# A change to a kernel

A Trainium2 kernel in raw Bass. Each change is traced through the code before it is run; then its result is given, and at the end why.

## The inputs

From the reference program:

~~~python
D_MODEL = 1024
BATCH = 1
SEQ = 256
DEPTH = 2
PLE_DIM = 256
D_FF = 2816
D_RNN = D_MODEL
RNN_BLOCKS = 16
RNN_BW = D_RNN // RNN_BLOCKS
CONV_W = 4
RG_C = 8.0
N_HEADS = 8
HEAD_DIM = 128
D_ATTN = N_HEADS * HEAD_DIM
Q_BLOCK = 128
N_IN = 2 * D_RNN + 3 * D_ATTN + N_HEADS + 2 * D_MODEL
EPS = 1e-6
GRID_W = 64
CTX_LEN = 256
CONV_WIDTH = 31
CONV_PAD = (CONV_WIDTH - 1) // 2
N_Q_HEADS = 16
N_KV_HEADS = 4
HEAD_DIM_2 = 64
WINDOW = 128
BLOCK = 128
ROPE_BASE = 10000.0
NORM_EPS = 1e-6
N_MOD = 9
N_CONV_LAYERS = (DEPTH + 1) // 2
N_ATTN_LAYERS = DEPTH // 2
Q_DIM = N_Q_HEADS * HEAD_DIM_2
KV_DIM = N_KV_HEADS * HEAD_DIM_2
_drawn_inputs = setup_inputs
def setup_inputs(seed=0):
    out = dict(first_inputs(seed))
    for name, value in second_inputs(seed + 1).items():
        if name != "x":
            out[name + "_2"] = value
    return out
def setup_inputs(seed=0):
    import zlib
    import numpy as np
    out = dict(_drawn_inputs(seed))
    spreads = {}
    factors = {'merge_b': 8.0,
     'rg_ba': 24.613,
     'rg_bx': 8.0,
     'q_norm': 5.802,
     'k_norm': 6.455,
     'ple_norm': 4.62,
     'ple_b_gate': 8.0,
     'conv_pw1_b_2': 8.0,
     'conv_dw_b_2': 5.441,
     'conv_ln_g_2': 2.688,
     'conv_ln_b_2': 7.131,
     'conv_pw2_b_2': 4.57,
     'attn_sink_2': 8.0}
    for name, (base, spread) in spreads.items():
        noise = np.random.default_rng([zlib.crc32(name.encode()), seed]).standard_normal(out[name].shape)
        drawn = base * np.exp(spread * noise) if base else spread * noise
        out[name] = __import__('jax').numpy.asarray(drawn.astype(out[name].dtype))
    for name, factor in factors.items():
        out[name] = (out[name] * factor).astype(out[name].dtype)
    return out
~~~

## The kernel

This version passes the check below. Parts that the changes do not touch are left out, as marked.

~~~python
import numpy as np
import concourse.bass as bass
from concourse import mybir
F32 = mybir.dt.float32
F32R = mybir.dt.float32r
ALU = mybir.AluOpType
ACT = mybir.ActivationFunctionType
AX_X = mybir.AxisListType.X
P = 128
T = 256
D = 1024
C = D // P
# ... lines 13 to 16 left out
HEADS = 8
# ... lines 18 to 85 left out
class Unit:
    def __init__(self, k):
        self.k = k
        self.par = k % 2
        self.raw = RAW_OF_UNIT.get(k, 0)
        self.slot = self.raw % 4
    def later(self, by):
        return Unit(self.k + by)
    def last(self):
        return self.k >= K2_END
    def depth(self):
        if self.k < K_SECOND and self.k % K_LAYER >= K_PLE:
            return C if (self.k % K_LAYER - K_PLE) % 2 == 0 else PLE // P
        for first in FFN_STARTS:
            if first + FFN_UNITS - 4 <= self.k < first + FFN_UNITS:
                return GROUPS[2]
        return C
    def raw_full(self):
        return 32 * (self.raw // 4 + 1)
    def split_free(self, t):
        return 2 * self.k + t + 5
    def hi_done(self, t):
        return 2 * self.k + t + 1
    def lo_done(self, t):
        return 2 * self.k + t + 9
    def mm_done(self, t):
        return 2 * self.k + t + 9
    def banks_free(self):
        return self.k // 2 + 1
    def read_out(self):
        return self.k // 2 + 2
# ... lines 117 to 140 left out
CO_IDENT, CO_LOW, CO_UP, CO_PICK, CO_SUM, CO_N = 0, 128, 256, 384, 424, 432
RO_COS, RO_SIN, RO_ROT, RO_DUP, RO_N = 0, 256, 512, 640, 896
def shape_constants():
    co = np.zeros((P, CO_N), np.float32)
    i = np.arange(P)
    co[:, CO_IDENT:CO_IDENT + P] = np.eye(P)
    co[:, CO_LOW:CO_LOW + P] = np.where(i[None, :] <= i[:, None], 0.0, NEG)
    co[:, CO_UP:CO_UP + P] = np.where(i[None, :] >= i[:, None], 0.0, NEG)
    for j in range(4):
        for r in range(2 * BATCH):
            co[32 * j + r, CO_SUM + r] = 1.0
    co[:, CO_PICK + 7] = 1.0
# ... lines 153 to 168 left out
    return co, ro
def build(nc, A, out):
# ... lines 171 to 179 left out
    with ctx:
        XX = sb("XX", [P, 2, C, T])
        Xx, Xc = XX[:, 0], XX[:, 1]
        Hh = sb("Hh", [P, 2, C, T], F32R)
# ... lines 184 to 225 left out
        co = sb("co", [P, CO_N])
# ... lines 227 to 230 left out
        ones = sb("ones", [P, P])
# ... lines 232 to 234 left out
        gain0 = sb("gain0", [P, C])
# ... lines 236 to 238 left out
        picks = sb("picks", [P, P], F32R)
        both_picks = sb("both_picks", [P, HEADS], F32R)
        eps, fb = half[:, R_LAYER:R_LAYER + 2], cur[0:HEADS, R_LAYER:R_LAYER + 2]
        assert off[0] <= nc.sbuf_usable_end, (off[0], nc.sbuf_usable_end)
        ident, low, up = (co[:, a:a + P] for a in (CO_IDENT, CO_LOW, CO_UP))
        u_rows = nc.dram_tensor("u_rows", (2, P, 2, T + 2 * PAD), F32).ap()
        prow = Gb[:].rearrange("p c t -> p (c t)")[:, 0:PAR_TILES * P].rearrange("p (n f) -> p n f", f=P)
        xtok = Qb[:].rearrange("p c t -> p (c t)").rearrange("p (n d) -> p n d", n=2)
# ... lines 247 to 262 left out
        dneg = tt_r[:, :, 384:512]
        dhigh, dlow = dneg[0:HEADS], dneg[32:32 + HEADS]
        scores = Tt[:, 0, 0:384]
        probsT = Tt[:, 1, 0:384]
        ps = ctx.enter_context(nc.psum_tensor("ps", [P, 8, 512], F32))
        def sem(name):
            return ctx.enter_context(nc.semaphore(name))
# ... lines 270 to 276 stand in the diff
        sqa_done, sqm_done = sem("sqa_done"), sem("sqm_done")
        gain_in, uh_done, u_there, r_there, a_done, ple_tanh = (
            sem(n) for n in ("gain_in", "uh_done", "u_there", "r_there", "a_done", "ple_tanh"))
        rs_done, rb_done = sem("rs_done"), sem("rb_done")
        sq_done, ss_done, std_done, hp_done, hh_done, h_done = (
            sem(n) for n in ("sq_done", "ss_done", "std_done", "hp_done", "hh_done", "h_done"))
        mixp_done, mixh_done = sem("mixp_done"), sem("mixh_done")
        final_done = sem("final_done")
        ctx_sq, ctx_added, ctx_ss, ctx_std, ctx_root, sqg_done, sqg_mm, r9_there = (
            sem(n) for n in ("ctx_sq", "ctx_added", "ctx_ss", "ctx_std", "ctx_root", "sqg_done", "sqg_mm", "r9_there"))
        tanh_done, fh_done, f_done = sem("tanh_done"), sem("fh_done"), sem("f_done")
        cur_there, wgate_in, wf_in, rg_mm, rg_tanh, la_done, rg_exp, keep_done, root_done = (
            sem(n) for n in ("cur_there", "wgate_in", "wf_in", "rg_mm", "rg_tanh", "la_done", "rg_exp",
                             "keep_done", "root_done"))
        gelu_sq, gelu_arg, gelu_tanh = sem("gelu_sq"), sem("gelu_arg"), sem("gelu_tanh")
        qk_sq, qk_ss, qk_std = sem("qk_sq"), sem("qk_ss"), sem("qk_std")
        f_mm, f_in, f_abs = sem("f_mm"), sem("f_in"), sem("f_abs")
        y_done, yh_done, ya_done = sem("y_done"), sem("yh_done"), sem("ya_done")
        wfh_done, wfs_there, low_there, rq_there, dneg_there, bc_done, qkn_done, s_done, nmax_done, exp_done, pn_done, tr_done, pt_done, pv_done, oh_done, \
            o_done = (sem(n) for n in ("wfh_done", "wfs_there", "low_there", "rq_there", "dneg_there", "bc_done", "qkn_done", "s_done", "nmax_done", "exp_done",
                                       "pn_done", "tr_done", "pt_done", "pv_done", "oh_done", "o_done"))
        r_done = sem("r_done")
        mp_done, mh_done, m_done = sem("mp_done"), sem("mh_done"), sem("m_done")
        p_in, p_turned, pth_done, p_there = (
            sem(n) for n in ("p_in", "p_turned", "pth_done", "p_there"))
        mod_added, half_added, sqh_done = sem("mod_added"), sem("half_added"), sem("sqh_done")
        mod_mm, mod_copied, mod_turned, mod_kept, ro_in = (
            sem(n) for n in ("mod_mm", "mod_copied", "mod_turned", "mod_kept", "ro_in"))
        u_done, taps4_mm, blocks_there, dw_mm = (sem(n) for n in ("u_done", "taps4_mm", "blocks_there", "dw_mm"))
        u_written = sem("u_written")
        shifted_in = [sem(f"shifted_in{i}") for i in range(2)]
        shifted_in_act = [sem(f"shifted_in_act{i}") for i in range(2)]
        cv_done, mu_mm, cen_done, csq_done, var_mm, mean_there, var_there, mb_done, cstd_done, z_done, zt_done, zp_done, zh_done, z_there = (
            sem(n) for n in ("cv_done", "mu_mm", "cen_done", "csq_done", "var_mm", "mean_there", "var_there", "mb_done", "cstd_done",
                             "z_done", "zt_done", "zp_done", "zh_done", "z_there"))
        rot_mm, rot_done, dup_mm, dup_done, sink_mm, sink_done = (
            sem(n) for n in ("rot_mm", "rot_done", "dup_mm", "dup_done", "sink_mm", "sink_done"))
        r2_done = sem("r2_done")
        s2_done, nm2_done, e2_done, pn2_done, tr2_done, pt2_done, pv2_done, oh2_done, o2_done = (
            sem(n) for n in ("s2_done", "nm2_done", "e2_done", "pn2_done", "tr2_done", "pt2_done", "pv2_done",
                             "oh2_done", "o2_done"))
        out_mm, out_copied, stored = sem("out_mm"), sem("out_copied"), sem("stored")
# ... lines 319 to 322 left out
        def two(ap):
            return ap.rearrange("p (s n) -> p s n", s=2)
# ... lines 325 to 352 left out
        def unscaled(norm):
            return (Hh, Hl) if norm % 4 == 3 else (Fh, Fl)
        def inverse_root(norm):
            return Rr[:, T:2 * T] if norm % 4 == 3 else Ss[:, T:2 * T]
        def gain_of(norm):
            if norm == 0:
                return lambda kc: gain0[:, kc:kc + 1]
            r = (R_FFN1, R_MIX, R_FFN2, R_PLE)[norm % 4]
            return lambda kc: par[:, norm // 4, r + kc:r + kc + 1]
        def head_row(what, h):
            return 32 * (2 * what + h % 2) + h // 2
        mod_rows = Rr[:, T:2 * T]
# ... lines 365 to 380 stand in the diff
                                (R_PLE, "ple_norm"), (R_PLEB, "ple_b_gate"), (R_QN, "q_norm"), (R_KN, "k_norm")):
                    rows_of_layers(0, r, A[name].rearrange("l (c p) -> c l p", p=P))
                rows_of_layers(0, R_CONV, A["conv_w"].rearrange("l k (c p) -> (k c) l p", p=P))
                for r, src in ((R_FINAL, A["final_norm"]), (R_PW1B, A["conv_pw1_b_2"][0]), (R_DWB, A["conv_dw_b_2"][0]),
                               (R_LNG, A["conv_ln_g_2"][0]), (R_LNB, A["conv_ln_b_2"][0]), (R_PW2B, A["conv_pw2_b_2"][0]),
                               (R_FING, A["final_g_2"]), (R_C, A["c_2"][0]), (R_CCTX, A["c_ctx_2"])):
                    row(2, r, src.rearrange("(c p) -> c p", p=P))
                row(2, R_NORM, A["norm_g_2"].rearrange("l n (c p) -> (l n c) p", p=P))
                row(3, 0, A["conv_dw_w_2"][0, 0:16].rearrange("k (c p) -> (k c) p", p=P))
                row(4, 0, A["conv_dw_w_2"][0, 16:TAPS].rearrange("k (c p) -> (k c) p", p=P))
                rows_of_layers(5, 0, A["ada_b_2"].rearrange("l (c p) -> c l p", p=P))
                with nc.allow_non_contiguous_dma(reason="sixteen values"):
                    sp.dma_start(fb, A["f_b"].rearrange("l h -> h l")).then_inc(small_in, 16)
                sp.dma_start(tiny[0:1, 48:64], A["attn_sink_2"]).then_inc(small_in, 16)
            def wait_for_slot(u):
# ... lines 396 to 398 left out
                if i is None:
                    sp.wait_ge(lo_done, Unit(k).lo_done(1))
                elif i in ADDED:
                    sp.wait_ge(mod_added, ADDED[i] + 1)
                else:
                    sp.wait_ge(mod_mm, i + 1)
            def load_members(k, before_member=None):
                for m, i in enumerate(i for i, place in enumerate(LOADED_AFTER) if place == k):
# ... lines 407 to 409 left out
                    rows = A["ada_w_2"][u.l].rearrange("(c p) n -> p c n", p=P)
                    wait_for_slot(u)
                    for h in (0, 1) if i in ADDED else (1, 0):
                        a = h * (C // 2)
                        sp.dma_start(raw[:, u.slot, a:a + C // 2, :],
                                     rows[:, a:a + C // 2, 256 * u.index:256 * u.index + 256]).then_inc(raw_full[u.slot], 16)
            def load_pair(u, halves):
                wait_for_slot(u)
# ... lines 418 to 423 stand in the diff
                wait_for_slot(u)
                for h in (1, 0):
                    a, n = h * (kc // 2), kc // 2
                    sp.dma_start(raw[:, u.slot, a:a + n, :], rows[:, k0 + a:k0 + a + n, col:col + 256]) \
                        .then_inc(raw_full[u.slot], 16)
                load_members(u.k, before_member)
            def load_ffn(k, w_in, w_out):
# ... lines 431 to 440 left out
            for l in range(DEPTH):
                load_ffn(l * K_LAYER, A["ffn1_w_in"][l], A["ffn1_w_out"][l])
                sp.wait_ge(zeroed, 1)
                sp.wait_ge(rg_mm, l * C + 1)
                for g, name in enumerate(("rg_wa", "rg_wx")):
                    blocks = A[name][l].rearrange("(j e) c d -> e c j d", e=2)
                    for e in range(2):
                        sl = slice(RNN_BW * e, RNN_BW * (e + 1))
                        sp.dma_start(wgate[sl, g, :, sl], blocks[e]).then_inc(wgate_in, 16)
                sp.wait_ge(f_mm, l + 1)
                with nc.allow_non_contiguous_dma(reason="eight columns"):
                    sp.dma_start(wf[:], A["w_in"][l].rearrange("(c p) n -> p c n", p=P)[:, :, 5 * D:5 * D + HEADS]) \
                        .then_inc(wf_in, 16)
                w_in = A["w_in"][l]
# ... lines 455 to 469 left out
                for j in range(4):
                    load_cols(Unit(k + M_RNN + j), A["w_rnn_out"][l], 256 * j)
                for j in range(4):
                    load_cols(Unit(k + M_ATT + j), A["w_attn_out"][l], 256 * j)
                for j in range(4):
                    load_cols(Unit(k + M_WO + j), A["w_o"][l], 256 * j)
                sp.wait_ge(pv_done, l * HEADS + HEADS)
                sp.dma_start(ptok, A["p"][l, 0].rearrange("(n p) d -> p n d", p=P)).then_inc(p_in, 16)
                if l == DEPTH - 1:
                    sp.wait_ge(s_done, DEPTH * HEADS)
                    sp.dma_start(ctok, A["ctx_2"][0].rearrange("(n p) d -> p n d", p=P)).then_inc(tok_in, 16)
                load_ffn(l * K_LAYER + K_FFN2, A["ffn2_w_in"][l], A["ffn2_w_out"][l])
                k = l * K_LAYER + K_PLE
                for j in range(4):
                    load_cols(Unit(k + 2 * j), A["ple_w_gate"][l], 256 * j)
                    load_cols(Unit(k + 2 * j + 1), A["ple_w_proj"][l], 256 * j, PLE // P)
            sp.wait_ge(rg_mm, DEPTH * C + 1)
            sp.dma_start(ro[:], A["ro"]).then_inc(ro_in, 16)
            load_ffn(K_SECOND, A["ffn1_wi_2"][0], A["ffn1_wo_2"][0])
            pw1 = A["conv_pw1_w_2"][0].rearrange("(c p) (h n) -> p c h n", p=P, h=2)
            pw2 = A["conv_pw2_w_2"][0]
            def spread_taps(j):
                if j >= 2:
                    sp.wait_ge(dw_mm, j - 1)
                sp.wait_ge(u_done, j + 1)
                sp.dma_start(u_rows[j % 2], upad[:, j % 2]).then_inc(u_written, 16)
                sp.wait_ge(u_written, 16 * (j + 1))
                for r in range(2):
                    sp.dma_start(shifted_row(j % 2, r), u_shifted(j % 2, r)).then_inc(shifted_in[j % 2], 16)
# ... lines 499 to 511 left out
            load_ffn(K2_FFN2, A["ffn2_wi_2"][0], A["ffn2_wo_2"][0])
            load_ffn(K2_L1, A["ffn1_wi_2"][1], A["ffn1_wo_2"][1])
            for i, j in enumerate((4, 5, 0, 1, 2, 3)):
                load_cols(Unit(K2_KV + i), A["attn_w_qkv_2"][0], 256 * j)
            for j in range(4):
                load_cols(Unit(K2_WO + j), A["attn_w_o_2"][0], 256 * j)
            load_ffn(K2_FFN4, A["ffn2_wi_2"][1], A["ffn2_wo_2"][1])
            for n in range(2):
                sp.wait_ge(out_copied, 2 * (n + 1))
                sp.dma_start(out[0, n * P:(n + 1) * P, :], otok[:, n, :]).then_inc(stored, 16)
            sp.wait_ge(stored, 32)
        @block.gpsimd
        def _(pool):
            nc.gpsimd.memset(cs[:], 0.0).then_inc(cs_zeroed, 1)
            nc.gpsimd.memset(wgate[:], 0.0).then_inc(zeroed, 1)
        @block.tensor
        def _(pe):
# ... lines 529 to 537 stand in the diff
                w = slice(P * t, P * t + P)
                o = out_of(u, t, n)
                nc.tensor.matmul(o, wh[:, u.par, kc, w], xh(kc), start=(kc == 0), stop=False)
                nc.tensor.matmul(o, wh[:, u.par, kc, w], xl(kc), start=False, stop=False)
                return nc.tensor.matmul(o, wl[:, u.par, kc, w], xh(kc), start=False, stop=(kc == kc_n - 1))
            def value_products(u, kc):
                for t in range(4):
                    tok = slice((t % 2) * P, (t % 2) * P + P)
                    o = ps[:, 2 * u.par + t // 2, (t % 2) * T:(t % 2 + 1) * T]
                    nc.tensor.matmul(o, Hh[:, t // 2, kc, tok], wh[:, u.par, kc, :], start=(kc == 0 and t % 2 == 0), stop=False,
# ... lines 548 to 550 left out
                    mm = nc.tensor.matmul(o, Hh[:, t // 2, kc, tok], wl[:, u.par, kc, :], start=False, stop=(kc == C - 1),
# ... lines 552 to 606 left out
            def sum_rows(b, ap, n, start, stop):
                for g in range(4):
                    mm = nc.tensor.matmul(ps[32 * g:32 * g + 32, b, 0:n // 4], ones[:, 0:32], quarter(ap, g, n),
# ... lines 610 to 632 left out
            def spread_row(b, s, at):
                for g in range(4):
                    one_row = ident[:, 32 * g:32 * g + 1].to_broadcast([P, P])
# ... lines 636 to 638 left out
            def spread_roots(b, count, n):
                pe.wait_ge(rs_done, count)
                for g in range(4):
                    one_row = ident[:, 32 * g:32 * g + 1].to_broadcast([P, P])
# ... lines 643 to 660 left out
            def sum_modulation(b):
                pe.wait_ge(mod_added, ModUnit(b, BATCH - 1).added())
                pe.wait_ge(mod_kept, b)
                for s in range(2):
                    for m in range(BATCH):
                        r = 2 * m + s
                        mm = nc.tensor.matmul(ps[32 * m:32 * m + 32, 5, 0:256], co[:, CO_PICK + 7 - r:CO_PICK + 39 - r],
                                              sums_at(b)[:, m, s, :], start=(s == 0), stop=(s == 1))
                mm.then_inc(mod_mm, BATCH)
            def turn_modulation(b):
# ... lines 671 to 673 left out
                for t in range(2):
                    mm = nc.tensor.matmul(ps[:, 5, T + 2 * BATCH * t:T + 2 * BATCH * (t + 1)],
                                          mod_rows[:, P * t:P * (t + 1)], co[:, CO_SUM:CO_SUM + 2 * BATCH],
# ... lines 677 to 686 left out
            def turn_patch(l):
                pe.wait_ge(p_in, l * 16 + 16)
                for i in range(4):
                    mm = nc.tensor.transpose(ps[:, 7, i * P:(i + 1) * P], ptok[:, i % 2, (i // 2) * P:(i // 2 + 1) * P],
                                             ident)
# ... lines 692 to 694 left out
            def norm_between(norm, sums_at=4, spread_at=7):
# ... lines 696 to 700 left out
                def spread_norm():
                    if norm in (0, 4):
                        keep_busy(6, 8 if norm == 0 else 5)
                    spread_roots(4, number(norm), T)
                return {sums_at: last_sum, spread_at: spread_norm}
            def ffn(k, fi, hn, n, after, next_stage=None, norm=None):
                for g, units in groups_of(k):
                    held = GROUPS[g]
                    for j, (kind, i, u) in enumerate(units):
                        if kind == "G" and norm is None and g == 0 and i < 2:
                            if i == 0:
                                def last_member():
                                    modulation(BATCH_AT[K_SECOND], (3,))
                                two_units(u, part(Hh, n), part(Hl, n), n, h_ready(hn), 2,
# ... lines 715 to 725 left out
                        elif kind == "G":
                            linear(u, part(Hh, n), part(Hl, n), n)
                        else:
                            done = fi * FC + g * 8
                            def ready(kc, done=done):
                                pe.wait_ge(f_done, done + (kc + 1))
                            linear(u, part(Fh, n), part(Fl, n), n, held, ready if i == 0 else None)
                        if g == 2 and kind == "O" and i >= 1 and summed_on_pe(after):
                            sum_squares(after, i - 1)
                        if u.k == 1:
# ... lines 736 to 742 stand in the diff
                        if u.k == CTX_SUM_AT:
                            pe.wait_ge(ctx_added, 1)
                            for t in range(2):
                                mm = sum_rows(6, Gb[:, t:t + 1, :], T, t == 0, t == 1)
                            mm.then_inc(ctx_ss, 1)
                        if u.k in P_TURN_AT:
                            pe.wait_ge(turned_out, 8 if u.k > K_LAYER else 4)
# ... lines 750 to 758 left out
                if next_stage is None:
                    sums(after, False, n)
                    keep_busy(6, 5)
                    sums(after, True, n)
                    keep_busy(6, 3)
                    spread_roots(4, number(after), n)
                else:
                    norm_sums(after, n, next_stage)
            def turn_tokens(src, bank0, which):
                for b in which:
                    for i in range(4):
# ... lines 770 to 779 stand in the diff
                for i, n in enumerate(PAR_ROWS):
                    mm = nc.tensor.transpose(ps[:, 5 + i // 4, (i % 4) * P:(i % 4) * P + n], prow[0:n, i, :],
                                             ident[0:n, 0:n])
                mm.then_inc(turned, 1)
                pe.wait_ge(small_in, 32)
                nc.tensor.matmul(ps[:, 7, 0:QH], ones[0:1, :], tiny[0:1, 48:64], start=True, stop=True) \
                    .then_inc(sink_mm, 1)
            for l in range(DEPTH):
# ... lines 788 to 793 left out
                for m in range(3, M_QK):
                    linear(Unit(k + m), part(Hh, T), part(Hl, T), T, ready=h_ready(l) if m == 3 else None)
# ... lines 796 to 798 left out
                    for kc in range(C):
                        nc.tensor.matmul(ps[0:HEADS, 4, 0:T], wfs[:, 0, kc, :], Hh[:, 0, kc, :], start=(kc == 0), stop=False)
                        nc.tensor.matmul(ps[0:HEADS, 4, 0:T], wfs[:, 0, kc, :], Hl[:, 0, kc, :], start=False, stop=False)
                        mm = nc.tensor.matmul(ps[0:HEADS, 4, 0:T], wfs[:, 1, kc, :], Hh[:, 0, kc, :], start=False,
                                              stop=(kc == C - 1))
                    mm.then_inc(f_mm, 1)
                def qk_sums(hp):
                    pe.wait_ge(qk_sq, l * 8 + 2 * hp + 2)
                    for what in range(2):
                        for t in range(2):
                            r = head_row(what, 2 * hp + t)
                            mm = nc.tensor.matmul(ps[r - hp:r - hp + 32, 5, 0:T], co[:, CO_PICK + 7 - hp:CO_PICK + 39 - hp],
# ... lines 811 to 824 left out
                def values_unit(hp, between):
                    u = Unit(k + M_V + hp)
                    for t in range(2):
# ... lines 828 to 832 left out
                        tok = slice(t * P, t * P + P)
                        for kc in range(C):
                            o = bank(u, t, T)
                            nc.tensor.matmul(o, Hh[:, 0, kc, tok], wh[:, u.par, kc, :], start=(kc == 0), stop=False)
                            nc.tensor.matmul(o, Hl[:, 0, kc, tok], wh[:, u.par, kc, :], start=False, stop=False)
                            mm = nc.tensor.matmul(o, Hh[:, 0, kc, tok], wl[:, u.par, kc, :], start=False,
                                                  stop=(kc == C - 1))
                    mm.then_inc(mm_done, 2)
                def turn_probs(h):
                    pe.wait_ge(pn_done, l * HEADS + (h + 1))
                    for b in range(3):
                        mm = nc.tensor.transpose(ps[:, 6, b * P:(b + 1) * P], scores[:, b * P:(b + 1) * P], ident)
                    mm.then_inc(tr_done, 1)
                def spread(h):
# ... lines 847 to 851 left out
                    for what in range(2):
                        r = head_row(what, h)
                        pick = picks[:, r:r + 1].to_broadcast([P, P])
# ... lines 855 to 858 left out
                def head_scores(h):
# ... lines 860 to 864 left out
                    pick = both_picks[:, h:h + 1].to_broadcast([P, P])
# ... lines 866 to 868 left out
                    nc.tensor.matmul(o[:, 0:3:2, :], picks[:], twice(lowr[:]), start=False, stop=False)
                    nc.tensor.matmul(o[:, 0:2, :], pick, twice(dneg[:, 0, :]), start=False, stop=False)
                    nc.tensor.matmul(o[:, 2, :], pick, dneg[:, 1, :], start=False, stop=True).then_inc(s_done, 1)
                def head_values(h):
# ... lines 873 to 875 left out
                    v = slice(h * P, h * P + P)
# ... lines 877 to 881 left out
                for i in range(8):
                    gates(i)
                    linear(Unit(k + M_QK + i), part(Hh, T), part(Hl, T), T)
# ... lines 885 to 908 left out
                for j in range(4):
                    u = Unit(k + M_GB + j)
                    linear(u, part(Hh, T), part(Hl, T), T, tiles=(0,))
                    step_middle(1 + j)
                    linear(u, part(Hh, T), part(Hl, T), T, tiles=(1,))
# ... lines 914 to 929 left out
                for j in range(4):
                    linear(Unit(k + M_WO + j), part(Hh, T, 1), part(Hl, T, 1), T, ready=m_ready if j == 0 else None)
# ... lines 932 to 935 left out
                for j in range(4):
# ... lines 937 to 939 left out
                    linear(u, part(Hh, T, 1), part(Hl, T, 1), T, ready=u_ready(l * 4 + 3) if j == 0 else None,
# ... lines 941 to 944 left out
                    linear(u.later(1), part(Hh, T), part(Hl, T), T, PLE // P)
# ... lines 946 to 949 left out
                if l == 1:
                    turn_modulation(l)
                    keep_busy(6, 8)
# ... lines 953 to 964 left out
            def place_taps():
                for g in range(4):
                    for r in range(QUAD):
                        taps = par_taps[:, 0:8 * QUAD * QUADS].rearrange("p (q r c) -> p q r c", r=QUAD, c=C)[:, :, r, :]
                        mm = nc.tensor.matmul(ps[32 * r:32 * r + 32, 6, QUADS * C * g:QUADS * C * (g + 1)]
                                              .rearrange("p (q c) -> p q c", c=C),
                                              ident[:, 32 * g:32 * g + 32], taps, start=True, stop=True)
                mm.then_inc(taps4_mm, 1)
            def depthwise(j):
                if j == C - 1:
                    pe.wait_ge(banks_free[0], Unit(K2_PW2).banks_free())
                    keep_busy(conv_bank(j), 2)
# ... lines 977 to 987 left out
            def first_mean():
                pe.wait_ge(cv_done, 1)
                nc.tensor.matmul(two(ps[:, 7, :]), ones[:], QK[:, :, 0, :], start=True, stop=True).then_inc(mu_mm, 1)
# ... lines 991 to 995 left out
            for j in range(C):
                linear(Unit(K2_CONV + j), part(Hh, 512), part(Hl, 512), 512, ready=h_ready(3) if j == 0 else None)
# ... lines 998 to 1013 left out
            modulation(BATCH_AT[K2_PW2], (3,))
            pe.wait_ge(var_there, 1)
            for g in range(4):
                one_row = ident[:, 32 * g:32 * g + 1].to_broadcast([P, P])
                mm = nc.tensor.matmul(ps[:, 6, P * g:P * g + P], one_row, Rr[:, P:2 * P], start=True, stop=True)
            mm.then_inc(mb_done, 1)
            spread_roots(7, 12, 512)
# ... lines 1021 to 1027 stand in the diff
            norm_sums(11, 512, K2_FFN2)
            ffn(K2_FFN2, 5, 4, 512, 12, K2_L1)
            ffn(K2_L1, 6, 5, 512, 13, K2_KV)
            pe.wait_ge(ro_in, 16)
            def rotate(i, src):
                ue = Unit(K2_KV if i == 0 else K2_Q + i - 1)
                pe.wait_ge(banks_free[ue.par], ue.read_out())
# ... lines 1035 to 1040 left out
            two_units(Unit(K2_KV), part(Hh, 512), part(Hl, 512), 512, h_ready(6), 2, second=value_products)
            turn_modulation(BATCH_AT[K2_KV])
            rotate(0, kraw[:, :, 0:T])
            for j in range(4):
# ... lines 1045 to 1054 left out
                if j < 3:
                    linear(Unit(K2_Q + j), part(Hh, T), part(Hl, T), T,
                           between={0: (), 1: {2: two_keys, 2 * C - 1: rotate_last},
                                    2: {C + 2: two_keys, 2 * C - 1: rotate_last}}[j])
            def scores2(v):
# ... lines 1060 to 1064 left out
                for e in range(2):
                    rows = slice(HD * e, HD * e + HD)
# ... lines 1067 to 1069 left out
            def turn_probs2(v):
# ... lines 1071 to 1073 left out
                for e in range(2):
                    for kb in range(4):
                        mm = nc.tensor.transpose(ps[:, 4 + e, kb * P:(kb + 1) * P], probs2[v % 2][e][:, kb * P:(kb + 1) * P],
                                                 ident)
# ... lines 1078 to 1098 left out
            linear(Unit(K2_Q + 3), part(Hh, T), part(Hl, T), T, between={C + 2: first_scores, 2 * C - 1: rotate_third})
# ... lines 1100 to 1124 left out
            for n in range(2):
                for b in range(2):
                    for i in range(4):
                        kc = 4 * b + i
                        pe.wait_ge(final_done, kc + 1)
                        mm = nc.tensor.transpose(ps[:, 2 * n + b, i * P:(i + 1) * P],
                                                 Xx[:, kc, n * P:(n + 1) * P], ident)
                    mm.then_inc(out_mm, 1)
        @block.scalar
        def _(act):
            def hi(u, t):
# ... lines 1136 to 1141 left out
                nc.scalar.activation(tile_of(wh[:, u.par], t, n), tile_of(raw[:, u.slot], t, n), ACT.Copy) \
                    .then_inc(hi_done, 1)
            def copy_modulation(b):
# ... lines 1145 to 1147 left out
                nc.scalar.activation(mod_rows, ps[:, 5, 0:T], ACT.Copy).then_inc(mod_copied, 1)
            def tanh_table():
                nc.scalar.activation(eps[:, 1:2], eps[:, 0:1], ACT.Tanh)
            def root_table():
                nc.scalar.activation(eps[:, 1:2], eps[:, 0:1], ACT.Sqrt)
# ... lines 1153 to 1155 left out
            def squares(norm_i, i, n, u=None):
                if i == 3:
                    root_table()
# ... lines 1159 to 1166 left out
                for s in reversed(range(n // T)):
                    ins = nc.scalar.activation(dst[:, s], (Xx, Xc)[s][:, 2 * i:2 * i + 2, :], ACT.Square)
                ins.then_inc(sq_done, 1)
            def last_squares(norm_i, n, u):
                root_table()
# ... lines 1172 to 1180 left out
            def unscaled_high(norm_i, i):
                uh, gain = unscaled(norm_i)[0], gain_of(norm_i)
                for t in range(2):
                    kc = 2 * i + t
                    ins = nc.scalar.activation(uh[:, 1, kc, :], Xx[:, kc, :], ACT.Copy, scale=gain(kc))
# ... lines 1186 to 1196 left out
            def deferred_norm(norm_i):
# ... lines 1198 to 1206 left out
                nc.scalar.activation(inverse_root(norm_i), ps[:, 4, 0:T], ACT.Copy).then_inc(r_there, 1)
# ... lines 1208 to 1217 left out
            def norm_parts(n, with_h, shift, after):
                for kc in range(C):
                    for s in range(n // T):
                        act.wait_ge(hp_done, parts_before(with_h) + n // T * kc + s + 1)
                        src = Pp[:, kc % 2, s * T:(s + 1) * T]
                        nc.scalar.activation(Hh[:, s, kc, :], src, ACT.Identity, bias=shift(kc, s)).then_inc(hh_done, 1)
                copy_modulation(BATCH_AT[after])
                tanh_table()
            def ffn(k, fi, n, after, norm=None):
                for g, units in groups_of(k):
                    for j, (kind, i, u) in enumerate(units):
# ... lines 1229 to 1232 left out
                        if u.k in CTX_COPY_AT:
                            for b in (CTX_COPY_AT[u.k], CTX_COPY_AT[u.k] + 1):
                                act.wait_ge(turned, b + 6)
                                nc.scalar.activation(Xc[:, 2 * b:2 * b + 2, :], two(ps[:, 6 + b % 2, :]), ACT.Copy) \
                                    .then_inc(turned_out, 1)
                        if u.k in CTX_SQUARE_AT:
                            act.wait_ge(turned_out, 8)
# ... lines 1240 to 1242 left out
                        if u.k in P_HIGH_AT:
                            act.wait_ge(p_turned, P_HIGH_AT[u.k] + 1)
                            nc.scalar.activation(Hh[:, 0, 0:2, :], two(ps[:, 7, :]), ACT.Copy).then_inc(pth_done, 1)
# ... lines 1246 to 1263 left out
                        if g == 2 and kind == "O" and i < 3:
                            squares(after, i, n, u)
                        if kind == "G":
                            act.wait_ge(banks_free[u.par], u.read_out())
                            dst = Fh[:, 0, i, :] if n == T else Fh[:, 0:2, i, :]
                            src = Pp[:, u.par, 0:n] if n == T else two(Pp[:, u.par, :])
                            nc.scalar.activation(dst, src, ACT.Copy).then_inc(fh_done, 1)
# ... lines 1271 to 1280 stand in the diff
            hi(Unit(0), 1)
            for i in range(4):
                squares(0, i, T)
            for t in range(2):
                hi(Unit(1), t)
            for l in range(DEPTH):
                deferred_norm(l * 4)
# ... lines 1288 to 1291 left out
                def mix_high(i):
                    act.wait_ge(mixp_done, l * 4 + (i + 1))
                    nc.scalar.activation(Hh[:, 0, 2 * i:2 * i + 2, :], two(Pp[:, i % 2, :]), ACT.Copy).then_inc(mixh_done, 1)
                def y_high(jp):
                    act.wait_ge(y_done, l * 4 + (jp + 1))
                    nc.scalar.activation(Fh[:, 0, 2 * jp:2 * jp + 2, :], two(Pp[:, jp % 2, :]), ACT.Copy).then_inc(yh_done, 1)
# ... lines 1298 to 1331 left out
                for m in range(3, M_QK):
# ... lines 1333 to 1339 left out
                    elif m == M_RX[0]:
                        act.wait_ge(wf_in, l * 16 + 16)
                        nc.scalar.activation(wfs[:, 0], wf[:], ACT.Copy).then_inc(wfh_done, 1)
# ... lines 1343 to 1370 left out
                def copy_probs(h):
                    act.wait_ge(tr_done, l * HEADS + (h + 1))
                    nc.scalar.activation(probsT, ps[:, 6, 0:384], ACT.Copy).then_inc(pt_done, 1)
                def head_out(h):
                    act.wait_ge(pv_done, l * HEADS + (h + 1))
                    nc.scalar.activation(Fh[:, 1, h, :], ps[:, 7, 0:T], ACT.Copy).then_inc(oh_done, 1)
                def head_exp(h):
                    act.wait_ge(nmax_done, l * HEADS + (h + 1))
                    for b, sl in enumerate((slice(0, P), slice(P, 3 * P))):
# ... lines 1380 to 1382 left out
                def normalise(h):
                    act.wait_ge(r_done, l * HEADS + (h + 1))
                    for b, sl in enumerate((slice(0, P), slice(P, 3 * P))):
                        ins = nc.scalar.activation(scores[:, sl], scores[:, sl], ACT.Copy, scale=tiny[:, 4 + b:5 + b])
# ... lines 1387 to 1404 left out
                for j in range(4):
# ... lines 1406 to 1409 left out
                    nc.scalar.activation(Hh[:, 1, 2 * j:2 * j + 2, :], two(Pp[:, j % 2, :]), ACT.Copy) \
# ... lines 1411 to 1417 left out
                for j in range(4):
# ... lines 1419 to 1441 left out
                    for t in range(2):
                        kc = 2 * j + t
                        ins = nc.scalar.activation(Gb[:, 2 * (j % 2) + t, :], Xx[:, kc, :], ACT.Square,
# ... lines 1445 to 1448 left out
            root_table()
# ... lines 1450 to 1478 left out
            root_table()
# ... lines 1480 to 1485 left out
            def z_high(kc):
                act.wait_ge(zp_done, kc + 1)
                nc.scalar.activation(Fh[:, 0:2, kc, :], two(Pp[:, kc % 2, :]), ACT.Copy).then_inc(zh_done, 1)
# ... lines 1489 to 1515 left out
            def query_copy(j):
                u = Unit(K2_Q + j)
                act.wait_ge(mm_done, u.mm_done(1))
                nc.scalar.activation(Qb[:, 2 * j:2 * j + 2, :], pair(u), ACT.Copy, scale=HD ** -0.5).then_inc(banks_free[u.par], 1)
            for j in range(6):
# ... lines 1521 to 1526 left out
                for kv in {3: (0, 1), 4: (2, 3)}.get(j, ()):
                    act.wait_ge(dup_mm, kv + 1)
                    nc.scalar.activation(kdup[:, kv, :], ps[:, 6 + kv % 2, :], ACT.Copy).then_inc(dup_done, 1)
            def head2_out(p):
                act.wait_ge(pv2_done, 2 * p + 2)
                nc.scalar.activation(Fh[:, 0, p, :], ps[:, 6 + p % 2, 0:T], ACT.Copy).then_inc(oh2_done, 1)
# ... lines 1533 to 1540 left out
            def copy_probs2(v):
                act.wait_ge(tr2_done, v + 1)
                for e in range(2):
                    ins = nc.scalar.activation(probsT2[v % 2][:, e, :], ps[:, 4 + e, :], ACT.Copy)
# ... lines 1545 to 1561 left out
            for n in range(2):
                for b in range(2):
                    act.wait_ge(out_mm, 2 * n + b + 1)
                    nc.scalar.activation(otok[:, n, 512 * b:512 * (b + 1)], ps[:, 2 * n + b, :], ACT.Copy) \
                        .then_inc(out_copied, 1)
        @block.vector
        def _(dve):
# ... lines 1569 to 1574 left out
            def lo(u, t):
                if u.last():
                    return
                dve.wait_ge(hi_done, u.hi_done(t))
                n = u.depth()
                V.tensor_tensor(tile_of(wl[:, u.par], t, n), tile_of(raw[:, u.slot], t, n),
                                tile_of(wh[:, u.par], t, n).bitcast(F32), ALU.subtract).then_inc(lo_done, 1)
# ... lines 1582 to 1596 left out
            def unscaled_low(norm_i, i):
                dve.wait_ge(uh_done, 4 * norm_i + (i + 1))
                (uh, ul), gain = unscaled(norm_i), gain_of(norm_i)
                for t in range(2):
                    kc = 2 * i + t
                    ins = stt(ul[:, 1, kc, :], Xx[:, kc, :], gain(kc), uh[:, 1, kc, :].bitcast(F32), ALU.mult, ALU.subtract)
                ins.then_inc(u_there, 1)
            def patch_low(l):
                dve.wait_ge(pth_done, l + 1)
                V.tensor_tensor(Hl[:, 0, 0:2, :], two(ps[:, 7, :]), Hh[:, 0, 0:2, :].bitcast(F32), ALU.subtract) \
# ... lines 1607 to 1616 left out
            def norm_parts(n, hn, gain, shift, next_unit=None):
                def product(kc):
                    for s in range(n // T):
                        x = (Xx, Xc)[s]
# ... lines 1621 to 1623 left out
                for kc in range(C):
                    for s in range(n // T):
                        dve.wait_ge(hh_done, parts_before(hn) + n // T * kc + s + 1)
                        p, h = Pp[:, kc % 2, s * T:(s + 1) * T], Hh[:, s, kc, :].bitcast(F32)
# ... lines 1628 to 1641 left out
            def keep_modulation(b):
                u = ModUnit(b, 0)
                tiles = slice(2 * u.index, 2 * (u.index + BATCH))
# ... lines 1645 to 1673 left out
            def ffn(k, fi, n, after, gate=None, norm=None):
                for g, units in groups_of(k):
                    for j, (kind, i, u) in enumerate(units):
# ... lines 1677 to 1689 left out
                        if u.k == K_SECOND + 3:
                            dve.wait_ge(rb_done, 10)
                            for kc in range(C):
                                stt(Xx[:, kc, :], Xx[:, kc, :], par[:, 2, R_FINAL + kc:R_FINAL + kc + 1], ps[:, 7, 0:T], ALU.mult,
# ... lines 1694 to 1733 left out
                        if last and 1 <= i < 3 and deferred(after):
                            unscaled_low(after, i - 1)
# ... lines 1736 to 1745 left out
                        elif gate is None:
                            dve.wait_ge(mm_done, u.mm_done(1))
                            x = Xx[:, 2 * i:2 * i + 2, :]
                            stt(x, pair(u), 0.25, x, ALU.mult, ALU.add).then_inc(banks_free[u.par], 1)
                            if last and i == 3 and deferred(after):
                                unscaled_low(after, i - 1)
                                unscaled_low(after, i)
# ... lines 1753 to 1764 left out
            def add_tile(u, t, kc, n, gate):
                for s in range(n // T):
                    x = (Xx, Xc)[s][:, kc, :]
# ... lines 1768 to 1796 left out
            def log1p_terms(z2, acc, odd):
                for j in odd:
                    stt(acc, acc, 2.0 / j, z2, ALU.add, ALU.mult)
                    dve.drain()
            def log1p_end(o, acc):
                stt(o, acc, 2.0, o, ALU.add, ALU.mult)
                dve.drain()
# ... lines 1804 to 1820 stand in the diff
                V.tensor_copy(cur[:, 0:R_LAYER], par[:, l, 0:R_LAYER])
                V.tensor_copy(tiny[0:HEADS, 12:13], fb[:, l:l + 1])
                dve.drain()
                V.tensor_scalar(half[:, 0:R_LAYER], cur[:, 0:R_LAYER], 0.5, None, ALU.mult).then_inc(cur_there, 1)
            def late_start():
                dve.wait_ge(turned, 5)
                for i, n in enumerate(PAR_ROWS):
# ... lines 1828 to 1859 left out
            for l in range(DEPTH):
# ... lines 1861 to 1866 left out
                def mix_product(i):
                    for t in range(2):
                        kc = 2 * i + t
                        ins = stt(Pp[:, i % 2, t * T:(t + 1) * T], Xx[:, kc, :], cur[:, R_MIX + kc:R_MIX + kc + 1], r,
                                  ALU.mult, ALU.mult)
                    ins.then_inc(mixp_done, 1)
                def mix_low(i):
                    dve.wait_ge(mixh_done, l * 4 + (i + 1))
                    V.tensor_tensor(Hl[:, 0, 2 * i:2 * i + 2, :], two(Pp[:, i % 2, :]), Hh[:, 0, 2 * i:2 * i + 2, :].bitcast(F32),
# ... lines 1876 to 1962 left out
                def recurrence(jp):
                    a = slice(2 * jp, 2 * jp + 2)
# ... lines 1965 to 1972 left out
                def recurrence_low(jp):
                    dve.wait_ge(yh_done, l * 4 + (jp + 1))
                    a = slice(2 * jp, 2 * jp + 2)
# ... lines 1976 to 2034 left out
                for j in range(4):
# ... lines 2036 to 2047 left out
                    V.tensor_tensor(Hl[:, 1, 2 * j:2 * j + 2, :], two(Pp[:, j % 2, :]),
                                    Hh[:, 1, 2 * j:2 * j + 2, :].bitcast(F32), ALU.subtract).then_inc(m_done, 1)
                for j in range(4):
                    u = Unit(k + M_WO + j)
                    lo(u.later(2), 0)
                    if 1 <= j < 3:
                        unscaled_low(l * 4 + 2, j - 1)
                    dve.wait_ge(mm_done, u.mm_done(1))
                    x = Xx[:, 2 * j:2 * j + 2, :]
                    stt(x, pair(u), 0.25, x, ALU.mult, ALU.add).then_inc(banks_free[u.par], 1)
                    if j == 3:
                        unscaled_low(l * 4 + 2, j - 1)
                        unscaled_low(l * 4 + 2, j)
# ... lines 2061 to 2067 left out
                for j in range(4):
# ... lines 2069 to 2078 left out
                    x = Xx[:, 2 * j:2 * j + 2, :]
                    stt(x, two(Ss[:]), 0.5, x, ALU.mult, ALU.add).then_inc(banks_free[u.par], 1)
                    if l == 0 and j >= 1:
                        unscaled_low(4, j - 1)
                    if l == 0 and j == 3:
                        unscaled_low(4, j)
# ... lines 2085 to 2114 left out
            dve.wait_ge(turned_out, 8)
# ... lines 2116 to 2133 left out
            def place_blocks(j):
                if j == 0:
                    for r in range(1, QUAD):
                        V.tensor_tensor(place4[:], (ident[:, 0:32] if r == 1 else place4[:]), ident[:, 32 * r:32 * r + 32], ALU.add)
# ... lines 2138 to 2149 left out
            for j in range(C):
# ... lines 2151 to 2178 left out
                for s in range(2):
                    x = (Xx, Xc)[s][:, j, :]
# ... lines 2181 to 2335 left out
            for kc in range(C):
                stt(Xx[:, kc, :], Xx[:, kc, :], par[:, 2, R_FING + kc:R_FING + kc + 1], ps[:, 4, 0:T], ALU.mult, ALU.mult) \
                    .then_inc(final_done, 1)
_INS = ["x", "p", "ffn1_norm", "ffn1_w_in", "ffn1_w_out", "mix_norm", "w_in", "merge_b", "conv_w", "conv_b", "rg_wa",
# ... lines 2340 to 2355 left out
~~~

## The check

Each version is built for the chip and then run in the instruction-level simulator with its race detector on. The run must end, and the outputs must be finite and agree with the reference within bounds. A version can fail by a data race, a semaphore race, a deadlock, NaN or inf, wrong values, a read of memory that it has not written, or a refusal by the build. The simulator fills memory that was never written with NaN and refuses most reads of bytes that still belong to an earlier tile.

## Change 1, to the kernel above

~~~diff
--- before.py
+++ after.py
@@ -270,7 +270,8 @@
         raw_full = [sem(f"raw_full{i}") for i in range(4)]
         hi_done, lo_done, mm_done = sem("hi_done"), sem("lo_done"), sem("mm_done")
         banks_free = [sem(f"banks_free{i}") for i in range(2)]
-        par_in, tok_in, small_in = sem("par_in"), sem("tok_in"), sem("small_in")
+        par_in, tok_in, small_in, co_in = sem("par_in"), sem("tok_in"), sem("small_in"), sem("co_in")
+        x_in = [sem(f"x_in{b}") for b in range(4)]
         zeroed, ones_there, turned, turned_out = sem("zeroed"), sem("ones_there"), sem("turned"), sem("turned_out")
         eps_there, lam_in, lam_exp, c_tanh, c_there, cs_zeroed = (
             sem(n) for n in ("eps_there", "lam_in", "lam_exp", "c_tanh", "c_there", "cs_zeroed"))
@@ -365,16 +366,17 @@
         block = ctx.enter_context(nc.Block())
         @block.sync
         def _(sp):
-            sp.dma_start(co[:], A["co"]).then_inc(tok_in, 16)
-            sp.dma_start(xtok, A["x"][0].rearrange("(n p) d -> p n d", p=P)).then_inc(tok_in, 16)
+            def load_tokens(b):
+                cols = slice(2 * P * b, 2 * P * (b + 1))
+                sp.dma_start(xtok[:, :, cols], A["x"][0].rearrange("(n p) d -> p n d", p=P)[:, :, cols]).then_inc(x_in[b], 16)
+            load_tokens(0)
+            load_tokens(1)
             def row(tile, r, src):
                 n = src.shape[0]
                 sp.dma_start(prow[r:r + n, tile, :], src).then_inc(par_in, 16)
             def rows_of_layers(tile, r, src):
                 n = src.shape[0]
                 sp.dma_start(prow[r:r + n, tile:tile + DEPTH, :], src).then_inc(par_in, 16)
-            with nc.allow_non_contiguous_dma(reason="a column of gains"):
-                sp.dma_start(gain0[:], A["ffn1_norm"][0].rearrange("(c p) -> p c", p=P)).then_inc(gain_in, 16)
             def load_params():
                 for r, name in ((R_FFN1, "ffn1_norm"), (R_MIX, "mix_norm"), (R_MERGE, "merge_b"), (R_CONVB, "conv_b"),
                                 (R_BA, "rg_ba"), (R_BX, "rg_bx"), (R_LAM, "rg_lambda"), (R_FFN2, "ffn2_norm"),
@@ -418,6 +420,9 @@
                 for h in range(2):
                     sp.dma_start(raw[:, u.slot, :, P * h:P * h + P], halves[:, :, h, :]) \
                         .then_inc(raw_full[u.slot], 16)
+                    if u.k == 0 and h == 0:
+                        load_tokens(2)
+                        load_tokens(3)
                 load_members(u.k)
             def load_cols(u, w, col, kc=C, k0=0, before_member=None):
                 rows = w.rearrange("(c p) n -> p c n", p=P)
@@ -529,9 +534,9 @@
             pe.sem_inc(mm_done, 8)
             pe.sem_inc(rg_mm, 1)
             pe.sem_inc(f_mm, 1)
-            def keep_busy(b, n):
+            def keep_busy(b, n, of=ident):
                 for _ in range(n):
-                    nc.tensor.matmul(ps[:, b, 0:P], ident, ident, start=True, stop=True)
+                    nc.tensor.matmul(ps[:, b, 0:P], of, of, start=True, stop=True)
             def out_of(u, t, n):
                 return bank(u, t, n) if n == T else two(bank(u, t))
             def three_products(u, xh, xl, n, kc, t, kc_n=C):
@@ -736,7 +741,7 @@
                             turn_params()
                         if u.k in CTX_TURN_AT:
                             b = CTX_TURN_AT[u.k]
-                            pe.wait_ge(tok_in, 48)
+                            pe.wait_ge(tok_in, 16)
                             if b > 0:
                                 pe.wait_ge(turned_out, 4 + b)
                             turn_tokens(ctok, 6, range(b, b + 2))
@@ -770,10 +775,13 @@
                         mm = nc.tensor.transpose(ps[:, bank0 + b - which[0], i * P:(i + 1) * P],
                                                  src[:, i % 2, (2 * b + i // 2) * P:(2 * b + i // 2 + 1) * P], ident)
                     mm.then_inc(turned, 1)
-            pe.wait_ge(tok_in, 32)
-            turn_tokens(xtok, 0, range(4))
-            keep_busy(6, 16)
             pe.wait_ge(ones_there, 1)
+            keep_busy(6, 4, ones[:])
+            pe.wait_ge(co_in, 16)
+            for b in range(4):
+                pe.wait_ge(x_in[b], 16)
+                turn_tokens(xtok, b, (b,))
+                keep_busy(6, 6)
             pe.wait_ge(turned_out, 4)
             def turn_params():
                 pe.wait_ge(par_in, 16 * PAR_LOADS)
@@ -1021,7 +1029,20 @@
             turn_modulation(BATCH_AT[K2_PW2])
             def z_ready(kc):
                 pe.wait_ge(z_there, kc + 1)
-            keep_busy(1, 16)
+            def idle_products():
+                a = Hh[:, 0, 7, 0:P]
+                for _ in range(4):
+                    nc.tensor.matmul(ps[:, 1, :], a, Hh[:, 0, 0:2, :].rearrange("p c t -> p (c t)"), start=True, stop=True)
+                for _ in range(4):
+                    nc.tensor.matmul(two(ps[:, 1, :]), a, Hh[:, 0:2, 0, :], start=True, stop=True)
+                for _ in range(4):
+                    nc.tensor.matmul(ps[:, 1, 0:T], a, Hh[:, 0, 0, :], start=True, stop=True)
+                for _ in range(4):
+                    nc.tensor.matmul(ps[0:32, 1, 0:T], a[:, 0:32], Hh[:, 0, 0, :], start=True, stop=True)
+                half_words = ones[:].bitcast(mybir.dt.bfloat16)
+                for _ in range(6):
+                    nc.tensor.matmul(ps[:, 1, 0:T], half_words[:, 0:P], half_words[:, 0:T], start=True, stop=True)
+            idle_products()
             two_units(Unit(K2_PW2), part(Fh, 512), part(Fl, 512), 512, z_ready, 1)
             linear(Unit(K2_PW2 + 2), part(Fh, 512), part(Fl, 512), 512)
             linear(Unit(K2_PW2 + 3), part(Fh, 512), part(Fl, 512), 512)
@@ -1271,10 +1292,18 @@
             def late_start():
                 act.wait_ge(cur_there, 1)
                 nc.scalar.activation(tiny[:, 32:48], par[:, 2, R_C:R_C + 16], ACT.Tanh, scale=0.5).then_inc(c_tanh, 1)
+            act.dma_start(co[:], A["co"]).then_inc(co_in, 16)
+            with nc.allow_non_contiguous_dma(reason="a column of gains"):
+                act.dma_start(gain0[:], A["ffn1_norm"][0].rearrange("(c p) -> p c", p=P)).then_inc(gain_in, 16)
             act.wait_ge(eps_there, 1)
+            root_table()
             act.wait_ge(gain_in, 16)
             for i in range(4):
-                act.wait_ge(turned_out, i + 1)
+                if i < 2:
+                    act.wait_ge(turned_out, i + 1)
+                else:
+                    act.wait_ge(turned, i + 1)
+                    nc.scalar.activation(Xx[:, 2 * i:2 * i + 2, :], two(ps[:, i, :]), ACT.Copy).then_inc(turned_out, 1)
                 unscaled_high(0, i)
                 if i == 1:
                     hi(Unit(0), 0)
@@ -1804,17 +1833,18 @@
             V.memset(ones[:], 1.0)
             V.memset(eps, EPS).then_inc(eps_there, 1)
             dve.drain().then_inc(ones_there, 1)
-            for b in range(4):
+            for b in range(2):
                 dve.wait_ge(turned, b + 1)
                 V.tensor_copy(Xx[:, 2 * b:2 * b + 2, :], two(ps[:, b, :])).then_inc(turned_out, 1)
-            unscaled_low(0, 0)
+            dve.wait_ge(co_in, 16)
+            V.tensor_copy(picks[:], ident)
+            V.tensor_tensor(both_picks[:], ident[:, 0:HEADS], ident[:, 32:32 + HEADS], ALU.add)
+            for i in range(2):
+                unscaled_low(0, i)
             lo(Unit(0), 0)
-            unscaled_low(0, 1)
-            lo(Unit(0), 1)
             for i in (2, 3):
                 unscaled_low(0, i)
-            V.tensor_copy(picks[:], ident)
-            V.tensor_tensor(both_picks[:], ident[:, 0:HEADS], ident[:, 32:32 + HEADS], ALU.add)
+            lo(Unit(0), 1)
             for t in range(2):
                 lo(Unit(1), t)
             def layer_constants(l):
~~~

### Trace

1. The hunks in order.
- Semaphores: `tok_in` loses two loads; `co_in` and `x_in[0..3]` are new.
- SP: the `co` and `gain0` loads leave this queue; `xtok` is loaded in four column blocks.
- `load_pair`: blocks 2 and 3 are issued between the two halves of unit 0.
- `keep_busy` gains `of=ident`.
- The context turn waits for `tok_in` 16 instead of 48.
- PE start: `ones` products in bank 6, then `co_in`, then per block `x_in[b]`, transposes into bank b, six more products.
- PW2: `keep_busy(1, 16)` becomes `idle_products()`, reading `Hh` and `ones`, writing bank 1.
- ACT: issues the `co` and `gain0` loads, adds a `root_table()`, copies `Xx` tiles 4 to 7 out of banks 2 and 3.
- DVE: copies only b = 0, 1; builds `picks` earlier; reorders the lows.

2. Do the token loads fill what the transposes read? Block b writes `xtok[:, :, 256b:256b+256]`. The transposes of b read `src[:, i % 2, (2*b + i//2)*P ...]`, which for i = 0..3 is columns 256b to 256b+255 of both row groups. For b = 0 that is 0 to 255, for b = 3 it is 768 to 1023. Each block has its own semaphore and `pe.wait_ge(x_in[b], 16)` asks for the full count, as the Trainium skill (DMA: Bandwidth & Descriptors) demands. Blocks 2 and 3 go out only if unit 0 passes through `load_pair`; the body of `load_ffn` is left out, but gate units come as pairs of halves. The printed lines show no block to that.

3. The `tok_in` counts. Only the `ctok` load still increments it in the printed code, giving 16, and the new wait is 16. Formerly 16 + 16 + 16 = 48. The two agree.

4. Who writes `co`, `gain0` and `ones` before their readers? The first PE use of `ones` follows `ones_there`, which sits on the DVE drain after the memset. `ident` is read by PE after `co_in` 16 and by DVE after its own `co_in` wait. ACT reads `gain0` after `gain_in` 16. DVE reads `gain0` in `unscaled_low`, after `uh_done`, which ACT increments later than that wait. Those readers are covered.

5. PSUM at the start. `turn_tokens(xtok, b, (b,))` uses bank `bank0 + b - which[0]` = b. `keep_busy(6, ...)` writes bank 6, which no reader touches here. DVE reads banks 0 and 1 after `turned` 1 and 2; ACT reads banks 2 and 3 after `turned` 3 and 4. PE then waits `turned_out` 4, two increments from DVE plus two from ACT, before moving on. No bank is shared by two engines.

6. Could a wait on `turned_out` be met by the wrong increment? ACT's waits are for 1 and 2, at i = 0 and 1, before ACT makes any increment. Only DVE's b = 0 and b = 1 can have contributed, in order. The final 4 needs all four. That is no semaphore race.

7. ACT start, by hand.
- i = 0: `turned_out` >= 1, `unscaled_high(0, 0)` reads `Xx[:, 0]`, `Xx[:, 1]`, written by DVE: ordered.
- i = 1: the same with 2 and tiles 2, 3, then `hi(Unit(0), 0)`.
- i = 2: `act.wait_ge(turned, 3)`, then `activation(Xx[:, 4:6, :], two(ps[:, 2, :]), ACT.Copy).then_inc(turned_out, 1)`, then straight into `unscaled_high(0, 2)`. Its printed opening has no wait: `uh, gain = ...`, then kc = 4, then `nc.scalar.activation(uh[:, 1, kc, :], Xx[:, kc, :], ACT.Copy, scale=gain(kc))`.
- i = 3: the same with bank 3, tiles 6 and 7.

8. Is the read of `Xx[:, 4]` ordered behind the write just issued on the same engine? ACT's queue is strict FIFO, but that is issue order. The Trainium skill (VectorE: DVE Perf Modes) measured stale same-engine reads between consecutive instructions with no semaphore, including a ScalarE accumulator output used as the next `scale`, and says that AWS's compiler takes a same-engine read-after-write to need a semaphore. The copy does increment `turned_out`, yet nothing on ACT waits for it before the read. The former code had `act.wait_ge(turned_out, i + 1)` in front of every `unscaled_high(0, i)`; the new branch drops it for i = 2 and 3.

9. Does this kernel itself order such pairs? In the feed-forward, ACT copies into `Xc` with `.then_inc(turned_out, 1)`, and ahead of its squaring step stands `act.wait_ge(turned_out, 8)`, a wait for ACT's own increments. DVE places `dve.drain()` between dependent steps, as in `layer_constants` and `log1p_terms`. So step 8 stays open as a fault: write of `Xx[:, 4:6]` and read of `Xx[:, 4]`, back to back, with neither wait nor drain between. It occurs on every run.

10. `squares(0, i, T)` also reads `Xx` on ACT; its left-out lines may wait. DVE's `unscaled_low(0, 2)` comes behind `uh_done` 3, raised by a later ACT instruction. Neither repairs the first read.

11. Does the new `root_table()` disturb anything? It reads `eps[:, 0:1]` after `eps_there` and writes `eps[:, 1:2]`, a dummy cell also written by the other table calls. No reader of that cell is printed.

12. DVE order for deadlock. ACT: high 0, high 1, hi(0,0), high 2, high 3, hi(0,1). DVE: low 0, low 1, lo(0,0), low 2, low 3, lo(0,1). Each DVE wait follows the ACT production in the same order, so no cycle arises.

13. `idle_products`. Moving widths are 512, 2 × 256, 256, 256 and 256; each output stays in bank 1. `half_words` is [P, 256] bf16 from fp32 1.0, hence 0 or 1.0, and the products are discarded. `Hh` was filled for the convolution units, and the printed rewrites for norm 11 come after PW2. The lines that free bank 1 are left out, though the replaced `keep_busy(1, 16)` wrote that bank at the same place. No certain fault is seen.

14. Weighing. The only fault found is the unordered write and read of `Xx` tiles 4 to 7 on ACT, met early and on every schedule. What remains uncertain is whether the detector reports a same-engine pair on ScalarE; the kernel's own wait in step 9 suggests that it does. The forecast is a data race.

Verdict before the run: it fails with a data race (chance of passing: 22 in 100).

### Result

The version failed with a data race.

~~~text
RaceCondition: Single-core race (core 0)
READ(XX_49) without proper synchronization with prior op WRITE(XX_49) which is Activation instruction #9, but this READ is only synchronized with Activation instructions through #0.
Prior Instruction I-23599 : ACT Activation wait:S[turned]>=3 out=[dt.float32@XX_49_set+1024:[[4096, 128], [1, 512]]] in=[dt.float32@ps_set+1024:[[4096, 128], [1, 512]], 0, 1, 0] func=ActivationFunctionType.Copy  update:S[turned_out]++1
Current Instruction I-23600 : ACT Activation out=[dt.float32r@Fh_53_set+3072:[[4096, 128], [1, 256]]] in=[dt.float32@XX_49_set+1024:[[4096, 128], [1, 256]], 0, dt.float32@gain0_89_set+4:[[8, 128], [1, 1]], 0] func=ActivationFunctionType.Copy 
~~~

## Trying a fix

Step 8 found it. I-23599, the ACT copy after `turned` 3, writes `XX` at +1024, tile 4; I-23600, `unscaled_high(0, 2)`, reads it, synchronized with ACT only through #0. The repair must supply a wait for the copy's `turned_out` increment, or an explicit drain, at i = 2 and i = 3 alike.

~~~diff
--- before.py
+++ after.py
@@ -1305,4 +1305,5 @@
                     act.wait_ge(turned, i + 1)
                     nc.scalar.activation(Xx[:, 2 * i:2 * i + 2, :], two(ps[:, i, :]), ACT.Copy).then_inc(turned_out, 1)
+                    act.wait_ge(turned_out, i + 1)
                 unscaled_high(0, i)
                 if i == 1:
~~~

ACT has already seen DVE's two increments, so counts 3 and 4 need its own copies, each issued ahead of the wait that needs it: no deadlock, and the total stays 4. The later squares and the low parts behind `uh_done` are ordered too, as they were before the patch. The risk is a second fault that this early race hid, most likely in `idle_products`, whose surroundings are left out, or in the moved constant loads. Passing is more likely than not. Chance of passing: 77 in 100.

The patched version passed the check.

The run confirms that a wait on ACT's own increment, at i = 2 and i = 3, clears the report and that no further fault shows in the check; the patched version was not run on a chip. The patch cures the fault and gives up only the overlap of each copy with its `unscaled_high`. No other printed place needs it. `idle_products` and the moved loads passed only together with the rest, so no hunk is proven alone.

## Why change 1 failed

The deciding rule comes from the message and from the check's treatment of the pair: program order on ACT does not publish a write to the next ACT instruction, while a wait on the writer's increment does. Before the change DVE wrote all four pairs of tiles, and `act.wait_ge(turned_out, i + 1)` stood before every read.

The stale reads that the Trainium skill (VectorE: DVE Perf Modes) measured are on DVE and for a ScalarE accumulator output. Harm on a chip from this plain copy is possible but unsettled.

The trace in hindsight. Steps 7 and 8 decided it and hold: step 7 followed ACT to the unguarded pair, and step 8 saw which wait was dropped.

Step 5 is false in "No bank is shared by two engines": PE writes banks 0 to 3, DVE reads 0 and 1, and ACT reads 2 and 3. What makes them safe is `turned`, b + 1 for bank b, ahead of the reads, and PE's wait for `turned_out` 4 before it moves on.

The result settles step 14's doubt whether a same-engine ScalarE pair is reported. Steps 2 (`load_ffn`), 10 (`squares`) and 13 (bank 1's release, the rewrites of `Hh`) rested partly on left-out lines; the patched version, which keeps those parts, passed in the simulator. The trace named no second fault, and none showed.

To carry over. When a change moves a producer onto its consumer's own engine, check that a wait that covers the write, such as one on the producer's increment, or a drain of that engine, stands between the write and the read; a wait for the producer's input, such as `turned`, does not order them.
